# A change to a kernel

A Trainium2 kernel in Tile. Each change is traced through the code before it is run; then its result is given, and at the end why.

## The inputs

From the reference program:

~~~python
D_MODEL = 1024
BATCH = 1
SEQ = 512
DEPTH = 1
DEC_BATCH = 8
DEC_SEQ = 8
PAST_LEN = 1024
PAGE_SIZE = 128
N_HEADS_A = 4
HEAD_DIM_A = 128
WIDTH_A = N_HEADS_A * HEAD_DIM_A
N_HEADS_B = 8
HEAD_DIM_B = 64
WIDTH_B = N_HEADS_B * HEAD_DIM_B
MIX_WIDTH = WIDTH_A + WIDTH_B
CONV_WIDTH = 4
CONV_CH = 3 * WIDTH_A
DELTA_CHUNK = 64
DILATED_PATTERNS = ((128, 1), (512, 4), (2048, 16))
MAX_WINDOW = 2048
Q_BLOCK = 128
D_FF = 4 * D_MODEL
NORM_EPS = 1e-6
SPLIT_SIZES = (3 * WIDTH_A, WIDTH_A, N_HEADS_A, N_HEADS_A, WIDTH_B, WIDTH_B, WIDTH_B)
PROJ_COLS = sum(SPLIT_SIZES)
kernel_name = "hymba_gdn_dilated_swa_step"
_drawn_inputs = setup_inputs
def setup_inputs(seed: int = 0) -> dict:
    key = jax.random.key(seed)
    ks = jax.random.split(key, 20)
    wbuf = min(MAX_WINDOW, PAST_LEN)
    f32 = jnp.float32
    dt = jnp.exp(jax.random.uniform(ks[10], (DEPTH, N_HEADS_A), f32, np.log(1e-3), np.log(1e-1)))
    return {
        "x_prompt": jax.random.normal(ks[0], (BATCH, SEQ, D_MODEL), f32),
        "x_sample": jax.random.normal(ks[1], (DEC_BATCH, DEC_SEQ, D_MODEL), f32),
        "cache_swa_k": jax.random.normal(ks[2], (DEPTH, DEC_BATCH, wbuf, N_HEADS_B, HEAD_DIM_B), f32),
        "cache_swa_v": jax.random.normal(ks[3], (DEPTH, DEC_BATCH, wbuf, N_HEADS_B, HEAD_DIM_B), f32),
        "state_delta": 0.1 * jax.random.normal(ks[4], (DEPTH, DEC_BATCH, N_HEADS_A, HEAD_DIM_A, HEAD_DIM_A), f32),
        "state_conv": jax.random.normal(ks[5], (DEPTH, DEC_BATCH, CONV_WIDTH - 1, CONV_CH), f32),
        "norm1_g": 1.0 + 0.05 * jax.random.normal(ks[6], (DEPTH, D_MODEL), f32),
        "w_in": jax.random.normal(ks[7], (DEPTH, D_MODEL, PROJ_COLS), f32) * D_MODEL ** -0.5,
        "conv_w": jax.random.normal(ks[8], (DEPTH, CONV_WIDTH, CONV_CH), f32) * CONV_WIDTH ** -0.5,
        "a_log": jnp.log(jax.random.uniform(ks[9], (DEPTH, N_HEADS_A), f32, 1.0, 16.0)),
        "dt_bias": dt + jnp.log(-jnp.expm1(-dt)),
        "delta_norm_g": 1.0 + 0.05 * jax.random.normal(ks[11], (DEPTH, HEAD_DIM_A), f32),
        "q_norm_g": 1.0 + 0.05 * jax.random.normal(ks[12], (DEPTH, HEAD_DIM_B), f32),
        "k_norm_g": 1.0 + 0.05 * jax.random.normal(ks[13], (DEPTH, HEAD_DIM_B), f32),
        "w_o": jax.random.normal(ks[14], (DEPTH, MIX_WIDTH, D_MODEL), f32) * MIX_WIDTH ** -0.5,
        "norm2_g": 1.0 + 0.05 * jax.random.normal(ks[15], (DEPTH, D_MODEL), f32),
        "w_up": jax.random.normal(ks[16], (DEPTH, D_MODEL, D_FF), f32) * D_MODEL ** -0.5,
        "w_down": jax.random.normal(ks[17], (DEPTH, D_FF, D_MODEL), f32) * D_FF ** -0.5,
    }
def setup_inputs(seed=0):
    import zlib
    import numpy as np
    out = dict(_drawn_inputs(seed))
    spreads = {}
    factors = {'q_norm_g': 8.0, 'delta_norm_g': 2.756}
    for name, (base, spread) in spreads.items():
        noise = np.random.default_rng([zlib.crc32(name.encode()), seed]).standard_normal(out[name].shape)
        drawn = base * np.exp(spread * noise) if base else spread * noise
        out[name] = __import__('jax').numpy.asarray(drawn.astype(out[name].dtype))
    for name, factor in factors.items():
        out[name] = (out[name] * factor).astype(out[name].dtype)
    return out
~~~

## The kernel

This version passes the check below. Parts that the changes do not touch are left out, as marked.

~~~python
from collections import deque
from contextlib import ExitStack
import numpy as np
import concourse.bass as bass
import concourse.tile as tile
from concourse import mybir
from concourse._compat import with_exitstack
F32 = mybir.dt.float32
F32R = mybir.dt.float32r
AF = mybir.ActivationFunctionType
OP = mybir.AluOpType
AX = mybir.AxisListType
D, SEQ, NB, TS, PAST = 1024, 512, 8, 8, 1024
NT = SEQ + NB * TS
KT = D // 128
HA, DA, HB, DB = 4, 128, 8, 64
CC = 3 * HA * DA
FF = 4 * D
NEG = -1.0e30
EPS = 1e-6
HALF = ((0, 288), (288, 576))
TT = [(0, 128), (128, 128), (256, 128), (384, 128), (512, 64)]
PATTERNS = ((128, 1), (512, 4), (2048, 16))
KROWS = [r for r in range(512) if r % 16 < TS] + list(range(512, PAST))
NK = len(KROWS)
BS = 16
def _lnm(d):
    d = np.asarray(d)
    m = np.zeros(d.shape)
    for w, s in PATTERNS:
        m += (d >= 0) & (d <= w) & (d % s == 0)
    return np.where(m > 0, np.log(np.maximum(m, 1)), NEG).astype(np.float32)
# ... lines 33 to 47 left out
    same = (tok[:, None] // 8) == (tok[None, :] // 8)
# ... lines 49 to 57 left out
_C = _consts()
_PAR = {"g1": KT, "g2": KT, "cw": 48, "dg": 1, "gq": 1, "gk": 1, "al": HA, "dt": HA}
_GROUP = {"sb": "cs", "sbn": "cs", "msel": "cs", "pb": "cf"}
def _offsets():
    off, n = {}, {}
    for k, c in [(k, v.shape[1]) for k, v in _C.items()] + list(_PAR.items()):
        w = "cp" if k in _PAR else _GROUP.get(k, "c")
        off[k] = (w, n.get(w, 0), c)
        n[w] = n.get(w, 0) + c
    return off, n
_OFF, _NC = _offsets()
class Task:
    def __init__(self, gen, t, bias, fill):
        self.gen, self.t, self.bias, self.fill = gen, t, bias, fill
        self.e, self.cond, self.queue, self.fresh, self.marks = None, None, deque(), True, {}
class Flow:
    LAT = {("PE", "DVE"): 200, ("PE", "ACT"): 200, ("DVE", "ACT"): 200, ("DVE", "DVE"): 127,
           ("ACT", "ACT"): 0, ("PE", "PE"): 0, ("POOL", "POOL"): 100}
    def __init__(self):
        self.free = dict.fromkeys(("PE", "ACT", "DVE", "POOL", "SP", "DMA"), 0.0)
        self.tasks, self.cur, self.now, self.steps = [], None, 0.0, 0
    def add(self, gen, bias=0.0, fill=False):
        self.tasks.append(Task(gen, self.now, bias, fill))
    def op(self, e, cost, emit, mark=None):
        self.cur.queue.append((e, cost, emit, self.cur.fresh, mark))
        self.cur.fresh = False
    def do(self, fn):
        self.cur.queue.append((None, 0, fn, False, None))
    def at(self, t):
        c = self.cur
        self.do(lambda: setattr(c, "t", max(c.t, t)))
    def join(self, mark):
        c = self.cur
        self.do(lambda: setattr(c, "t", max(c.t, c.marks[mark])))
    def spawn(self, gen, bias=0.0):
        self.do(lambda: self.add(gen, bias))
    def start(self, c):
        e, _, _, fresh, _ = c.queue[0]
        lat = 150 if e == "SP" else self.LAT.get((c.e, e), 140) if fresh or c.e != e else 0
        return max(self.free[e], c.t if c.fill or c.e is None else c.t + lat)
    def issue(self, c, s):
        e, cost, emit, _, mark = c.queue.popleft()
        emit()
        self.free[e] = t = s + cost
        if e == "SP":
            self.free[e] = s + 525
            self.free["DMA"] = max(self.free["DMA"], s + 1100) + cost
            t = self.free["DMA"] + 1510
        self.now = self.free[e] if c.fill else t
        if mark is None:
            if not c.fill:
                c.t, c.e = t, e
        elif callable(mark):
            mark(t)
        else:
            c.marks[mark] = t
# ... lines 114 to 157 left out
def hymba_step(ctx: ExitStack, tc: tile.TileContext, a):
    nc = tc.nc
    fl = Flow()
    done = set()
    PSUM = bass.MemoryType.PSUM
    cap, live, pools, home = {}, {}, {}, {}
    def klass(pool, name, n, uses):
        cap[name], pools[name], live[name] = n, pool, 0
        for u, m in uses.items():
            cap[u], live[u], home[u] = m, 0, name
    def get(use, shape, name, dt=F32):
        k = home[use]
        free = lambda: live[use] < cap[use] and live[k] < cap[k]
        while not free():
            yield free
        live[use] += 1
        live[k] += 1
        return pools[k].tile(shape, dt, name=name, tag=k, bufs=cap[k])
    def rel(*uses):
        def go():
            for u in uses:
                live[u] -= 1
                live[home[u]] -= 1
        fl.do(go)
    def sig(x):
        fl.do(lambda: done.add(x))
    def size(x):
        n = 1
        for q in x.shape[1:]:
            n *= q
        return n
    on_psum = lambda x: x.tensor.space == PSUM
    ap = lambda x: not isinstance(x, (int, float))
    def mm(out, lhsT, rhs, start, stop, share=1):
        n = size(rhs)
        cost = max(n / 2.4 + 3, 108) if rhs.dtype == F32R else max(n * 4 / 2.4 + 4, 108)
        fl.op("PE", cost / share, lambda: nc.tensor.matmul(out, lhsT, rhs, start=start, stop=stop,
                                                           skip_group_check=True))
    def tr(out, in_, k):
        fl.op("PE", 97, lambda: nc.tensor.transpose(out, in_, ident[:k, :k]))
    def act(out, in_, func=AF.Copy, bias=0.0, scale=1.0, accum=None, mark=None, extra=0):
        cost = (51 if on_psum(in_) else 93) + size(in_) / 1.2 + extra
        cost += (93 if accum is not None else 0) + (93 if ap(bias) or ap(scale) else 0)
        fl.op("ACT", cost, lambda: nc.scalar.activation(out, in_, func, bias=bias, scale=scale,
                                                        accum_out=accum), mark)
    def dve(emit, out, in_, extra=0, fast=False, mark=None):
        fast = fast and not on_psum(out) and not on_psum(in_)
        fl.op("DVE", 68 + size(in_) / (1.92 if fast else 0.96) + extra, emit, mark)
    def tt(out, x, y, op, mark=None):
        dve(lambda: nc.vector.tensor_tensor(out, x, y, op=op), out, x, mark=mark)
    def ts(out, x, s1, s2, op0, op1=None):
        k = {} if op1 is None else {"op1": op1}
        dve(lambda: nc.vector.tensor_scalar(out, x, s1, s2, op0=op0, **k), out, x, 61 if ap(s1) else 0, True)
    def stt(out, x, s, y, op0, op1, mark=None):
        dve(lambda: nc.vector.scalar_tensor_tensor(out, x, s, y, op0=op0, op1=op1), out, x,
            61 if ap(s) else 0, mark=mark)
    def cp(out, x, mark=None):
        dve(lambda: nc.vector.tensor_copy(out, x), out, x, 0, True, mark)
    def red(out, x):
        dve(lambda: nc.vector.tensor_reduce(out, x, axis=AX.X, op=OP.add), out, x)
    def recip(out, x):
        dve(lambda: nc.vector.reciprocal(out, x), out, x, size(x) * 7)
    def reduce2(out, x, y, scale, init, op0, op1, acc):
        dve(lambda: nc.vector.tensor_tensor_reduce(out, x, y, scale, init, op0, op1, accum_out=acc), out, x)
    def add_min(out, x, y, m):
        reduce2(out, x, y, -1.0, NEG * -4.0, OP.add, OP.min, m)
    def dot(out, x, y, acc):
        reduce2(out, x, y, 1.0, 0.0, OP.mult, OP.add, acc)
    def pool_tt(out, x, y, op, mark=None):
        fl.op("POOL", 60 + size(x) / 0.47, lambda: nc.gpsimd.tensor_tensor(out, x, y, op=op), mark)
    def pool_cp(out, x, mark=None):
        fl.op("POOL", 200, lambda: nc.gpsimd.tensor_copy(out, x), mark)
    def pool_set(out, v, mark=None):
        fl.op("POOL", 60 + size(out) / 0.96, lambda: nc.gpsimd.memset(out, v), mark)
    def pow_m_half(out, in_, n, mark=None):
        fl.op("POOL", 300 + 165 * n, lambda: nc.gpsimd.tensor_tensor(
            out, in_, neghalf[:in_.shape[0], :n], op=OP.pow), mark)
    def dma(dst, src, mark=None):
        fl.op("SP", 4 * size(dst) * dst.shape[0] / 360.0, lambda: nc.sync.dma_start(dst, src), mark)
    go_on = lambda t: None
    f = lambda t: t.bitcast(F32)
    cpool = ctx.enter_context(tc.tile_pool(name="consts", bufs=1))
    bpool = ctx.enter_context(tc.tile_pool(name="big", bufs=6))
    kpool = ctx.enter_context(tc.tile_pool(name="mid", bufs=13))
    upool = ctx.enter_context(tc.tile_pool(name="low", bufs=16))
    ppool = ctx.enter_context(tc.tile_pool(name="ps", bufs=8, space=PSUM))
    dram = ctx.enter_context(tc.tile_pool(name="dr", bufs=1, space=bass.MemoryType.DRAM))
    ctx.enter_context(tc.manual_schedule())
    klass(bpool, "B", 6, {"big": 6})
    WR = 3
    klass(kpool, "K", 13, {"wr": WR, "wh": 2, "wl": 2, "kv": 3, "es": 2, "so": 2, "ex": 3, "k": 13})
    klass(upool, "U", 16, {"st": 2, "nat": 7, "sq": 2, "cv": 4, "E": 1, "e": 4, "t": 3, "h1": 8, "rq": 4, "u": 16})
    klass(ppool, "P", 8, {"pa": 7, "x": 2, "g": 3, "s": 2, "sp": 3, "pt": 2, "pv": 1, "d": 3})
    def now(use, shape, name, dt=F32):
        try:
            next(get(use, shape, name, dt))
        except StopIteration as e:
            return e.value
        raise AssertionError(name)
    BIG, MID, ROW = [128, KT, NT], [128, 1040], [128, 612]
    ct = lambda shape, name, dt=F32: cpool.tile(shape, dt, name=name, tag=name, bufs=1)
    ctile = {"cp": ct([128, _NC["cp"]], "cp"), "c": ct([128, _NC["c"]], "c"), "cs": now("k", MID, "cs")}
    C = {k: ctile[w][:, o:o + n] for k, (w, o, n) in _OFF.items() if w in ctile}
    ident, ones = C["ident"], C["ones"]
    GROUPS = (("q1", 260, 4), ("q2", 260, 4), ("k", 512, 2), ("v", 512, 2))
    items, chunk, ready = [], {}, {}
    for g, n, kk in GROUPS:
        for i in range(KT // kk):
            chunk[g, i] = len(items)
            items.append((a["w" + g][i], kk * n))
    for c in range(16):
        chunk["b", c] = len(items)
        items.append((a["wb"][c], 1024))
    for kh in (1, 0):
# ... lines 272 to 278 left out
    for kind, c in order:
        for i in range(4):
            chunk[kind, c, i] = len(items)
            items.append((a["wu"][4 * c + i] if kind == "u" else a["wd"][c, i], 1024))
    raw = {}
    def loader():
        for i, (src, cols) in enumerate(items):
            if i == chunk["o", 1, 1]:
                yield lambda: "prompt_attn" in done
            r = yield from get("wr", MID, "wr")
            dma(r[:, :cols], src, lambda t, i=i, r=r: raw.update({i: (r, t)}))
            yield 0
    def mark(d, k, v):
        c = fl.cur
        fl.do(lambda: d.update({k: (v, c.t)}))
    def splitter():
        for i, (src, cols) in enumerate(items):
            yield lambda: i in raw
            r, t = raw.pop(i)
            h = yield from get("wh", MID, "wh", F32R)
            l = yield from get("wl", MID, "wl", F32R)
            fl.at(t)
            act(h[:, :cols], r[:, :cols])
            tt(l[:, :cols], r[:, :cols], f(h[:, :cols]), OP.subtract)
            mark(ready, i, (h, l))
            rel("wr")
    def take(i):
        if i not in ready:
            yield lambda: i in ready
        w, t = ready.pop(i)
        fl.at(t)
        return w
# ... lines 311 to 321 left out
    cvs = cvt[:, :288].rearrange("p (c t) -> p c t", c=12)
    cvo = cvt[:, 288:].rearrange("p (c t) -> p c t", c=12)
    for t_, v in ((neghalf, -0.5), (var1, 1.0), (ba, 0.0), (qbd, 0.0)):
        nc.gpsimd.memset(t_, v)
    xt, xk = {}, {}
    def load_x():
        dma(ctile["cp"], a["cp"], go_on)
        for k in range(KT):
            dma(xr[:, k], a["xT"][:, k], lambda t, k=k: xt.update({k: t}))
            if k in (1, 5):
                yield 700
        for d, s in ((ctile["c"], "c"), (cvs, "cvs"), (ctile["cs"][:, :_NC["cs"]], "cs")):
            yield 3000
            dma(d, a[s])
            sig(s)
    xs2 = None
    def prep_x():
        nonlocal xs2
        acc = yield from get("st", [128, NT], "acc")
        sq = yield from get("st", [128, NT], "sq")
        xs2 = yield from get("k", [128, 1024], "xs2", F32R)
        xs2 = xs2.rearrange("p (k t) -> p k t", k=KT)
        for k in range(KT):
            yield lambda: k in xt
            fl.at(xt[k])
            g = C["g1"][:, k:k + 1]
            act(xh[:, k], xr[:, k], scale=g)
            stt(xl[:, k], xr[:, k], g, f(xh[:, k]), OP.mult, OP.subtract)
            mark(xk, k, 0)
            for i, x in enumerate((xh, xl)):
                pool_cp(xs2[:, k, i * 64:(i + 1) * 64], f(x[:, k, 512:]), "xs")
            fl.do(lambda k=k, c=fl.cur: xk.update({("s", k): (0, c.marks["xs"])}))
        for k in range(KT):
            s = sq if k else acc
            act(s, xr[:, k], AF.Square)
            if k:
                pool_tt(acc, acc, sq, OP.add)
            yield 0
        p = yield from token_sums(acc)
        moment(var1, p)
        rel("x", "st", "st", "big")
        pow_m_half(rs1, var1, 5)
        yield 0
        stt(rq1, rs1, 1.0 / DB, rs1, OP.mult, OP.mult)
        sig("rs1")
        yield from row_bcast(rbc, rs1)
        sig("rbc")
    def token_sums(src):
        p = yield from get("x", [128, 5], "ssum")
        for t, (o, n) in enumerate(TT):
            mm(p[:n, t:t + 1], src[:, o:o + n], ones[:, 0:1], True, True)
        yield 0
        return p
    def moment(dst, p):
        for r0, r1, c0, c1 in ((0, 128, 0, 4), (0, 64, 4, 5)):
            ts(dst[r0:r1, c0:c1], p[r0:r1, c0:c1], 1.0 / D, EPS, OP.mult, OP.add)
    def row_bcast(dst, src):
        for t0, t1 in ((0, 4), (4, 5)):
            p = yield from get("x", [128, 512], "rowb")
            o0 = TT[t0][0]
            for t in range(t0, t1):
                o, n = TT[t]
                tr(p[:, o - o0:o - o0 + n], src[:n, t:t + 1].to_broadcast([n, 128]), n)
            w = min(512, NT - o0)
            act(dst[:, o0:o0 + w], p[:, :w])
            rel("x")
    nat = {}
    ct4 = lambda shape, name: cpool.tile(shape, F32, name=name, tag=name, bufs=4)
    vn = [now("u", [m, 512], f"vn{t}") for t, (o, m) in enumerate(TT)]
    dv = dram.tile([SEQ, 512], F32, name="dv")
    qkT = now("big", [128, 2, 4, NT], "qkT")
    def take_a(g, t, n, p):
        o, m = TT[t]
        if g in ("q1", "k"):
            nat[g[0], t] = yield from get("nat", [128, 512], "nat")
        if g == "q2":
# ... lines 398 to 459 left out
    def qk_norm(w, t):
        o, m = TT[t]
        x = nat.pop((w, t))
        s = yield from get("sq", [128, 512], "sqn")
        act(s[:m], x[:m], AF.Square)
        ss = ct4([128, 16], "ss")
        yield 0
        red(ss[:m, :8], s[:m].rearrange("p (h d) -> p h d", d=DB))
        rel("sq")
        yield lambda: "rs1" in done
        ts(ss[:m, :8], ss[:m, :8], rq1[:m, t:t + 1], EPS, OP.mult, OP.add)
        pow_m_half(ss[:m, 8:], ss[:m, :8], 8)
        yield 0
        ts(ss[:m, 8:], ss[:m, 8:], rs1[:m, t:t + 1], None, OP.mult)
# ... lines 474 to 494 left out
    def store_k():
        yield lambda: "C" in done
        dma(a["kT"], qkT[:, 1])
        sig("kT")
    units = [(p, i) for p in range(4) for i in range(4)]
    mob, pvs, spb = {}, {}, {}
    live["unit"] = 0
    def prompt_attn():
        yield lambda: all((w, t) in done for w in "qk" for t in range(4)) and "sample_attn" in done
        spb["S"] = yield from get("k", MID, "spb")
        spb["t"] = spb["S"][:, 512:1024]
        dma(spb["t"], a["cf"], go_on)
        for t in range(4):
            vn[t] = yield from get("u", [128, 512], "vp")
            dma(vn[t], dv[TT[t][0]:TT[t][0] + 128], "vp")
        fl.join("vp")
        sig("vp")
        for n in range(len(units)):
            yield lambda: live["unit"] < 3
            live["unit"] += 1
            fl.spawn(unit(n), BU)
            yield 0
    def unit(u):
        p, i = units[u]
        n = (i + 1) * 128
        rows = slice(0, 64), slice(64, 128)
        e = yield from get("ex", MID, "e")
        e = [e[:, h * 512:h * 512 + n] for h in range(2)]
        sm = ct4([128, 2, 4], "sm")
        ps = []
        if u and ("s", u - 1) not in done:
            yield lambda: ("s", u - 1) in done
        for h in range(2):
            ps.append((yield from get("s", [128, 512], "sc")))
        sig(("s", u))
        for h in range(2):
            mm(ps[h][:, :n], qkT[rows[h], 0, p, i * 128:(i + 1) * 128], qkT[rows[h], 1, p, :n], True, True, 2)
        yield 0
        for h in range(2):
            add_min(e[h], ps[h][:, :n], spb["t"][:, 512 - n:], sm[:, h, 0:1])
            rel("s")
            yield 0
        for h in range(2):
            act(e[h], e[h], AF.Exp, sm[:, h, 0:1], -1.0, sm[:, h, 1:2])
        yield 0
        recip(sm[:, :, 2:3], sm[:, :, 1:2])
        xs = []
        for h in range(2):
            ts(e[h], e[h], sm[:, h, 2:3], None, OP.mult)
            yield 0
            if u and ("x", u - 1) not in done:
                yield lambda: ("x", u - 1) in done
            pt = yield from get("pt", [128, 4, 128], "ptp")
            for j in range(i + 1):
                tr(pt[:, j], e[h][:, j * 128:(j + 1) * 128], 128)
            yield 0
            x = yield from get("e", [128, 4, 128], "eT")
            xs.append(x)
            (act if h else cp)(x[:, :i + 1], pt[:, :i + 1])
            rel("pt")
        rel("ex")
        sig(("x", u))
        yield 0
        yield lambda: u == 0 or ("pv", u - 1) in done
        if i == 0:
            pvs[p] = yield from get("pv", [128, 4, 128], "pv")
# ... lines 561 to 577 left out
    def kv_loader():
        for q in range(48):
            bp, r = divmod(q, 12)
            kind, r = divmod(r, 6)
            par, pc = divmod(r, 3)
            x = yield from get("kv", MID, "kv")
            x = x[:, :1024]
            dma(x, a["cv" if kind else "ck"][2 * bp + par, pc], lambda t, x=x: kvq.append((x, t)))
            yield 0
    sbt = ctile["cs"][:, _OFF["sb"][1]:_OFF["sb"][1] + NK + 64]
    def sample_attn():
# ... lines 589 to 593 left out
        def piece(a_):
            yield lambda: len(kvq) > used
            fl.at(kvq[used][1])
            return kvq[used][0].rearrange("p (a k) -> p a k", a=a_)
        for bp in range(4):
            s1 = yield from get("sp", [128, 512], "s1")
            s2 = yield from get("sp", [128, 320], "s2")
            for par in range(2):
                for pc in range(3):
                    x = yield from piece(4)
                    for p in range(4):
                        r = slice(p * 32, p * 32 + 32)
                        dst = s1[r, pc * 256:pc * 256 + 256] if pc < 2 else s2[r, :256]
                        mm(dst, qbd[:, p, 2 * bp + par], x[:, p], par == 0 and pc in (0, 2), False, 4)
                    used += 1
                    rel("kv")
                    yield 0
                for p in range(4):
                    mm(s2[p * 32:p * 32 + 32, 256:320], qbd[:, p, 2 * bp + par], qkT[:, 1, p, 512:], False, False, 4)
            e = yield from get("es", [128, 832], "es")
            sm = ct4([128, 12], "sms")
            cp(sbt[:, NK:], C["sbn"][:, bp * 64:bp * 64 + 64])
            add_min(e[:, :512], s1, sbt[:, :512], sm[:, 0:1])
            add_min(e[:, 512:], s2, sbt[:, 512:], sm[:, 1:2])
            rel("sp", "sp")
            tt(sm[:, 2:3], sm[:, 0:1], sm[:, 1:2], OP.min)
            yield 0
            act(e, e, AF.Exp, sm[:, 2:3], -1.0, sm[:, 3:4])
# ... lines 622 to 639 left out
            for par in range(2):
# ... lines 641 to 649 left out
                for p in range(4):
                    mm(o[p * 32:p * 32 + 32, par], x[:64, 6, p * 32:p * 32 + 32],
                       vn[4][:64, p * 128:(p + 1) * 128], False, False, 4)
            rel("es")
            oc = ct4([128, 64], "oc")
            ts(oc, o[:, 0, :64], sm[:, 5:6], None, OP.mult)
            for q in range(1, 4):
                stt(oc, o[:, q // 2, (q % 2) * 64:(q % 2) * 64 + 64], sm[:, 5 + q:6 + q], oc, OP.mult, OP.add)
            rel("sp")
            yield 0
            pt = yield from get("sp", [128, 128], "ocT")
            tr(pt[:64], oc, 128)
            v = pt[:64].rearrange("d (p a h q) -> d p a h q", p=4, a=2, h=2)
# ... lines 663 to 673 left out
    UW = 604
    def gemm(wh, wl, x_h, x_l, nk, stride, off, after, need=None):
        for hf, (c0, c1) in enumerate(HALF):
            p = yield from get("g", [128, 288], "pg")
            for j in range(nk):
                s = slice(j * stride + off, j * stride + off + 128)
                if need and need(j, hf) not in done:
                    yield lambda: need(j, hf) in done
                mm(p, wh[:, s], x_h[:, j, c0:c1], j == 0, False)
                mm(p, wh[:, s], x_l[:, j, c0:c1], False, False)
                mm(p, wl[:, s], x_h[:, j, c0:c1], False, j == nk - 1)
                yield 0
            fl.spawn(after(hf, p))
# ... lines 687 to 704 left out
    def dest(kind, h):
        if kind < 2:
            return sil["qk"][:, 2 * h + kind]
        return sil["vz"][:, h if kind == 2 else 4 + h]
    def smp(t):
        return t[:, 515:603].rearrange("p (b t) -> p b t", t=11)
    by8 = lambda x: x.rearrange("p (b t) -> p b t", t=TS)
    def conv_in(c, hf, p, u):
        yield lambda: "rbc" in done
        if hf == 0:
            tt(u[:, 3:291], p, rbc[:, :288], OP.mult)
        else:
            tt(u[:, 291:515], p[:, :224], rbc[:, 288:512], OP.mult)
            tt(smp(u)[:, :, 3:], by8(p[:, 224:]), by8(rbc[:, 512:]), OP.mult)
            sig(("u", c))
        rel("g")
    def conv(c, u, y):
        h, kind = divmod(c, 3)
        ct_ = kind * HA + h
        us = smp(u)
        pool_set(u[:, 0:3], 0.0)
        pool_cp(us[:, :, 0:3], cvs[:, ct_].rearrange("p (b t) -> p b t", t=3))
        yield lambda: ("u", c) in done
        w = C["cw"][:, ct_ * 4:ct_ * 4 + 4]
        ts(y[:, :600], u[:, 0:600], w[:, 0:1], None, OP.mult)
        for i in range(1, 4):
            yield 0
            stt(y[:, :600], u[:, i:i + 600], w[:, i:i + 1], y[:, :600], OP.mult, OP.add)
        pool_cp(cvo[:, ct_, 0:3], u[:, 512:515], "cvo")
        pool_cp(cvo[:, ct_, 3:].rearrange("p (b t) -> p b t", t=3), us[:, :, 8:], "cvo")
        yield 0
        act(u[:, :600], y[:, :600], AF.Tanh, scale=0.5)
# ... lines 737 to 742 left out
    def gate_in(h, hf, p):
        c0, c1 = HALF[hf]
        tt(dest(3, h)[:, c0:c1], p, rbc[:, c0:c1], OP.mult)
        rel("g")
        if hf:
            sig(("z", h))
        yield 0
    def gate(h, y):
        yield lambda: ("z", h) in done
        d = dest(3, h)
        act(y[:, :NT], d, AF.Tanh, scale=0.5)
        yield 0
        stt(d, y[:, :NT], 1.0, d, OP.add, OP.mult)
        rel("cv")
        sig(("gate", h))
# ... lines 758 to 766 left out
        act(bet, b3, AF.Tanh, scale=0.5)
# ... lines 768 to 771 left out
        act(t0, t0, AF.Exp, scale=-1.0)
# ... lines 773 to 801 left out
    dl = dram.tile([16, 129, 128], F32, name="dl")
    dT = dram.tile([16, 129, 128], F32, name="dT")
    dU = dram.tile([16, 129, 128], F32, name="dU")
    sl = dram.tile([4, 65, 64], F32, name="sl")
    sU = dram.tile([4, 65, 64], F32, name="sU")
    def dap(t, ap_, off=0):
        return bass.AP(tensor=t.tensor, offset=t.offset + off, ap=ap_)
    def zero_fill():
        yield 25000
        z = yield from get("k", [128, 129], "zero")
        pool_set(z, 0.0)
        yield 0
        for t in (dT, dU):
            dma(dap(t, [[2064, 128], [129, 16], [1, 129]]), z[:, None, :].to_broadcast([128, 16, 129]))
            yield 8000
        dma(dap(sU, [[130, 128], [1, 129]]), z)
        dma(dap(sU, [[130, 128], [1, 1]], 129), z[:, 0:1])
        rel("k")
    def gains():
        yield 2600
        ts(gq8, C["gq"], DB ** -0.5, None, OP.mult)
        ts(dgh, C["dg"], 0.5, None, OP.mult)
    chunks = lambda x: x.rearrange("p (c d) -> p c d", d=128)
    kd, L, Vb, Tm, U, AT, S = ([None] * HA for _ in range(7))
    dx = {}
    ssk, ssq, s1, s2n, sv, rk, tq, brk = (ct([128, HA, 5], n) for n in ("ssk", "ssq", "s1", "s2n", "sv", "rk", "tq", "brk"))
    sso, ro = ct([128, 5, HA], "sso"), ct([128, 5, HA], "ro")
# ... lines 829 to 831 left out
    def head_decay(h):
        yield lambda: "decay" in done
        E = yield from get("E", [128, NT], "E")
# ... lines 835 to 837 left out
        ps = yield from get("x", [64, 64], "pgs")
# ... lines 839 to 888 left out
        fl.do(lambda c=fl.cur: dlt.append(c.marks["dl"]))
# ... lines 890 to 898 left out
        cap.update(g=2, d=5, wr=2)
# ... lines 900 to 917 left out
    def head_tokens(h):
        yield lambda: "C" in done and ("at", h) in done and ("conv", 2, h) in done
        yield lambda: h == 0 or ("vt", h - 1) in done
        qT, kT, vT = sil["qk"][:, 2 * h], sil["qk"][:, 2 * h + 1], sil["vz"][:, h]
        part = lambda x, c: x[:, c * 128:(c + 1) * 128]
        bc = lambda x: x.to_broadcast([128, 4, 128])
        p = yield from get("d", [128, 4, 128], "pvt")
        for c in range(4):
            tr(p[:, c], part(vT, c), 128)
        pss = yield from get("d", [64, 3, 128], "pss")
        for i, x in enumerate((kT, qT, vT)):
            tr(pss[:, i], x[:, 512:], 128)
        yield 0
        tt(Vb[h][:, :4], p, bc(sv[:, h, :4, None]), OP.mult)
        rel("d")
        sig(("vt", h))
        act(kd[h][:64, 4], pss[:, 0], scale=eGl[:64, 4, h:h + 1])
        act(Vb[h][:64, 4], pss[:, 2], scale=sv[:64, h, 4:5])
        scr = yield from get("t", [128, 128], "scr")
        act(scr[:64], pss[:, 1], AF.Square, accum=ssq[:64, h, 4:5])
        rel("d")
        sig(("vs", h))
        yield 0
        p = yield from get("d", [128, 4, 128], "pk")
        for c in range(4):
            tr(p[:, c], part(kT, c), 128)
        yield 0
        tt(kd[h][:, :4], p, bc(eGl[:, :4, h:h + 1]), OP.mult)
        rel("d")
        sig(("vb", h))
        yield 0
        p = yield from get("d", [128, 4, 128], "pq")
        for c in range(4):
            tr(p[:, c], part(qT, c), 128)
        yield 0
        for c in range(4):
            act(scr, p[:, c], AF.Square, accum=ssq[:, h, c:c + 1])
        rel("d", "t")
        ts(tq[:, h], ssq[:, h], 128 * EPS, 512 * EPS * EPS, OP.mult, OP.add)
        sig(("tq", h))
    def substitution(nb, n, src, buf):
        lb, T, Ut, pr = (x.rearrange("p (a b) -> p a b", a=n) for x in buf)
        pool_set(T, 0.0, "T")
# ... lines 961 to 972 left out
    def sub_sample():
        yield lambda: all(("L", h) in done for h in range(HA))
        blocks = [[520, 32], [64, 8], [1, 8]]
        smp = yield from get("u", [64, 512], "smp")
        dx["smp"], dx["Us"] = smp, smp[:, 256:].rearrange("p (h c) -> p h c", h=HA)
        T, Ut = yield from substitution(32, 8, dap(sl, blocks), [smp[:32, i * 64:(i + 1) * 64] for i in range(4)])
        dma(dap(sU, blocks), Ut)
        yield 0
        dma(dx["Us"], dap(sU, [[64, 64], [65 * 64, HA], [1, 64]]))
        sig("Us")
# ... lines 983 to 1006 left out
    def ybufs():
        yield lambda: "C" in done
        for _ in range(2):
            y = yield from get("k", MID, "Y")
            pool_set(y[:, :1024], 0.0)
            fl.do(lambda y=y: YS.append(y))
        yield lambda: all(("U", h) in done for h in range(HA))
        rel("k", "k")
    def levels(h):
# ... lines 1016 to 1022 left out
        for s in (16, 32, 64):
# ... lines 1024 to 1030 left out
            if s < 64:
                y0 = 0 if s == 16 else 512
                Y = chunks(ys[:, y0:y0 + 512])
# ... lines 1034 to 1036 left out
            else:
                Y = yield from get("t", [128, 4, 64], "Y64")
# ... lines 1039 to 1050 left out
            for i, x in enumerate((Uf, Tf)[:2 if s < 64 else 1]):
                d = blk(x, 1 - i)
                tt(d, d, pu[:, i].rearrange("p c (n s) -> p (c n) s", s=s), OP.subtract)
            rel("d")
            yield 0
        fl.do(lambda: YS.append(ys))
        sig(("U", h))
    def chain_end(c, h):
        act(osq(), Vb[h][:, c], AF.Square, accum=sso[:, c, h:h + 1])
        rel("d")
        sig(("o", c, h))
        yield 0
    def chain(h):
        yield lambda: ("U", h) in done and ("vb", h) in done
        qT, kT = sil["qk"][:, 2 * h], sil["qk"][:, 2 * h + 1]
        qs, vv = (dx["qv"][:, i + h * 128:i + h * 128 + 128] for i in (0, 512))
        for c in range(4):
# ... lines 1068 to 1087 left out
            else:
                cp(S[h], p[:, 3])
                cp(o, p[:, 0], "o")
            fl.spawn(chain_end(c, h))
            yield 0
        dma(a["delta_prompt"][h], S[h])
        sig(("chain", h))
    osq = lambda: cpool.tile([128, 128], F32, name="osq", tag="osq", bufs=2)
    def sample_start():
        yield lambda: "C" in done
        kq = yield from get("k", MID, "kq")
        dx["kq"] = kq[:, :1024].rearrange("p (b c) -> p b c", b=NB)
        pool_set(kq[:, :1024], 0.0)
        vbd = yield from get("k", MID, "vbd")
        dx["vbd"] = vbd[:64, :1024].rearrange("p (b v) -> p b v", b=NB)
        sig("ss")
    def chain_sample(h):
        yield lambda: "ss" in done and "Us" in done and ("vs", h) in done
        if h:
            yield lambda: ("cs", h - 1) in done
        qT, kT = sil["qk"][:, 2 * h, 512:], sil["qk"][:, 2 * h + 1, 512:]
        kq, vbd, Us = dx["kq"], dx["vbd"], dx["Us"]
        qs, vv = dx["smp"][:, :128], dx["smp"][:, 128:256]
        SO = yield from get("so", MID, "so")
        SO = SO[:, :1024]
        dma(SO, a["sd"][:, h], "so")
        SO = SO.rearrange("p (b v) -> p b v", b=NB)
        for x, o in ((kT, 0), (qT, 64)):
            d = bass.AP(tensor=kq.tensor, offset=kq.offset + o, ap=[kq.ap[0], [136, NB], [1, TS]])
            cp(d, by8(x))
        yield 0
        fl.join("so")
        p = yield from get("d", [128, 4, 128], "cs")
        for b in range(NB):
            mm(p[:, 0], kq[:, b], SO[:, b], b == 0, b == NB - 1)
        sig(("cs", h))
        o = Vb[h][:64, 4]
        if h:
            yield lambda: ("sn", h - 1) in done
        yield 0
        stt(o, p[:64, 0], s2n[:64, h, 4:5], o, OP.mult, OP.add)
        act(qs, p[64:, 0], mark="qs")
        pool_tt(SO, SO, eGLs[:, :, h:h + 1].to_broadcast([128, NB, 128]), OP.mult, "so")
        yield 0
        mm(p[:64, 2], Us[:, h], o, True, True)
        yield 0
        act(vv, p[:64, 2])
        yield 0
        mm(p[:64, 3], AT[h][:64, 512:], vv, True, True)
        yield 0
        stt(o, qs, eG[:64, 4, h:h + 1], p[:64, 3], OP.mult, OP.add)
        rel("d")
        act(osq()[:64], o, AF.Square, accum=sso[:64, 4, h:h + 1])
        sig(("o", 4, h))
        tt(vbd, vv[:, None, :].to_broadcast([64, NB, 128]),
           C["oh8"][:64, :, None].to_broadcast([64, NB, 128]), OP.mult)
        yield 0
        fl.join("so")
        for i in range(2):
            ps = yield from get("d", [128, 512], "sn")
            mm(ps, kd[h][:64, 4], vbd[:, 4 * i:4 * i + 4], True, True)
            yield 0
            d = SO[:, 4 * i:4 * i + 4]
            tt(d, d, ps.rearrange("p (b v) -> p b v", b=4), OP.add)
            rel("d")
        sig(("sn", h))
        dma(a["delta_sample"][:, h], SO)
        rel("so")
    def head_out(c):
        n = 128 if c < 4 else 64
        yield lambda: all(("o", c, h) in done and ("tq", h) in done for h in range(HA)) and "moa" in dx
        moa = dx["moa"]
        o = dx["VB"][:, c]
        v = ct4([128, HA], "vo")
        stt(v[:n], sso[:n, c], 1.0 / DA, tq[:n, :, c], OP.mult, OP.add)
        pow_m_half(ro[:n, c], v[:n], HA)
        yield 0
# ... lines 1165 to 1171 left out
        cols = slice(c * 128, c * 128 + n)
# ... lines 1173 to 1178 left out
    def after_front():
        yield lambda: all(("conv", k, h) in done and ("gate", h) in done for k in range(3) for h in range(HA))
        dma(a["conv"], cvo)
        rel("u", "u")
    def after_attn():
        yield lambda: all(("attn", p) in done for p in range(4)) and "kT" in done
        for t in range(4):
            dma(a["v_prompt"][TT[t][0]:TT[t][0] + 128], vn[t])
        rel("u", "u", "u", "u", "big")
        sig("prompt_attn")
        dx["moa"] = yield from get("big", [128, 2, 4, NT], "moa", F32R)
    def after_delta():
        yield lambda: all(("chain", h) in done and ("sn", h) in done for h in range(HA))
        rel("k", "k", "k", "k", "u", "u", "u", "u", "u", "big", "big")
        yield lambda: all(("out", c) in done for c in range(5))
        rel("big")
        cap.update(g=6, wr=4, wh=3, wl=3)
        sig("delta")
    h1, hx, st2, rest = [None] * KT, {}, {}, {}
    R2 = ct([128, 5], "R2")
    nc.gpsimd.memset(R2, 1.0)
    def load_res():
        yield lambda: "prompt_attn" in done
        for m in range(KT):
            x = yield from get("h1", [128, NT], "h1")
            dma(x, a["xT"][:, m], lambda t, m=m: rest.update({m: t}))
            h1[m] = x
            sig(("res", m))
            yield 0
# ... lines 1208 to 1220 left out
        act(xh_, x, scale=g)
# ... lines 1222 to 1253 left out
    def stats2():
        yield lambda: all(("sq", m, hf) in done for m in range(8) for hf in range(2))
        p = yield from token_sums(st2["acc"])
        moment(R2, p)
        rel("x")
        recip(R2, R2)
        yield 0
        yield from row_bcast(st2["R"], R2)
        sig("R2b")
    hid = {}
    def relu2(c, i, hf, p):
        yield lambda: "R2b" in done
        c0, c1 = HALF[hf]
        rq = yield from get("rq", [128, 2, 288], "rq")
        r, q = rq[:, 0], rq[:, 1]
        stt(r, p, 0.0, st2["R"][:, c0:c1], OP.max, OP.mult)
        stt(q, p, 0.0, r, OP.max, OP.mult)
        rel("g")
        act(hid[c][:, 0, i, c0:c1], q)
        tt(hid[c][:, 1, i, c0:c1], q, f(hid[c][:, 0, i, c0:c1]), OP.subtract)
        rel("rq")
        sig(("hid", c, i, hf))
    def add_down(m, hf, p, last):
        c0, c1 = HALF[hf]
        tt(h1[m][:, c0:c1], p, h1[m][:, c0:c1], OP.add)
        rel("g")
        if last:
            yield 0
            dma(a["yT"][:, m, c0:c1], h1[m][:, c0:c1])
        yield 0
# ... lines 1284 to 1302 left out
    BU, BC, BS, BL, BA = 0, 0, 0, 0, 0
# ... lines 1304 to 1323 left out
        fl.add(head_tokens(h))
    fl.add(ybufs())
    fl.add(sample_start())
    fl.add(prompt_attn())
    fl.add(after_attn())
    for h in range(HA):
        fl.add(chain(h))
# ... lines 1331 to 1340 left out
def _c(x):
    return np.ascontiguousarray(x)
def _layout(i):
# ... lines 1344 to 1347 left out
    par = {
        "g1": g["norm1_g"][0].reshape(KT, 128).T, "g2": g["norm2_g"][0].reshape(KT, 128).T,
        "cw": g["conv_w"][0].reshape(4, 12, 128).transpose(2, 1, 0).reshape(128, 48),
        "dg": g["delta_norm_g"][0].reshape(128, 1), "gq": np.tile(g["q_norm_g"][0], 2).reshape(128, 1),
        "al": rep(g["a_log"][0], 128), "dt": rep(g["dt_bias"][0], 128),
        "gk": np.tile(g["k_norm_g"][0], 2).reshape(128, 1),
# ... lines 1354 to 1358 left out
    qkva, z, b, a_, qb, kb, vb = np.split(w, np.cumsum([CC, 512, 4, 4, 512, 512]), axis=1)
    qq = np.concatenate([qb, b, a_], axis=1)
    def rows(m, kk):
        return m.reshape(KT // kk, kk, 128, -1).transpose(0, 2, 1, 3).reshape(KT // kk, 128, -1)
    d["wq1"], d["wq2"] = rows(qq[:, :260], 4), rows(qq[:, 260:], 4)
    d["wk"], d["wv"] = rows(kb, 2), rows(vb, 2)
    def cols(m, n):
        k, c = m.shape
        return m.reshape(k // 128, 128, c // n, n).transpose(2, 1, 0, 3).reshape(c // n, 128, -1)
    heads = qkva.reshape(D, 3, HA, DA).transpose(0, 2, 1, 3).reshape(D, CC)
    d["wb"] = cols(np.concatenate([heads, z], axis=1), 128)
    wo = g["w_o"][0]
    d["wo"] = np.stack([cols(wo[:512], 256), cols(wo[512:], 256)], axis=1)
# ... lines 1372 to 1380 left out
_OUT = {
# ... lines 1382 to 1385 left out
def kernel(**inputs):
# ... lines 1387 to 1392 left out
    for name, v in lay.items():
        arrays[f"in_{name}_dram"] = v
        args[name] = nc.dram_tensor(f"in_{name}_dram", v.shape, mybir.dt.from_np(v.dtype),
                                    kind="ExternalInput").ap()
    for name, shape in _OUT.items():
        args[name] = nc.dram_tensor(f"out_{name}_dram", shape, F32, kind="ExternalOutput").ap()
# ... lines 1399 to 1416 left out
~~~

## The check

Each version is built for the chip and then run in the instruction-level simulator with its race detector on. The run must end, and the outputs must be finite and agree with the reference within bounds. A version can fail by a data race, a semaphore race, a deadlock, NaN or inf, wrong values, a read of memory that it has not written, or a refusal by the build. The simulator fills memory that was never written with NaN and refuses most reads of bytes that still belong to an earlier tile. Tile gives a tile its slot at its first write; tiles of one tag take their slots in the order in which the code first writes them, while other ready work may be reordered; a deadlock over slots is found when the kernel is built.

## Change 1, to the kernel above

~~~diff
--- before.py
+++ after.py
@@ -73,9 +73,11 @@
 class Flow:
     LAT = {("PE", "DVE"): 200, ("PE", "ACT"): 200, ("DVE", "ACT"): 200, ("DVE", "DVE"): 127,
            ("ACT", "ACT"): 0, ("PE", "PE"): 0, ("POOL", "POOL"): 100}
+    TICK = 10240 / 3
     def __init__(self):
         self.free = dict.fromkeys(("PE", "ACT", "DVE", "POOL", "SP", "DMA"), 0.0)
         self.tasks, self.cur, self.now, self.steps = [], None, 0.0, 0
+        self.win = [0, 0.0, False]
     def add(self, gen, bias=0.0, fill=False):
         self.tasks.append(Task(gen, self.now, bias, fill))
     def op(self, e, cost, emit, mark=None):
@@ -95,9 +97,17 @@
         e, _, _, fresh, _ = c.queue[0]
         lat = 150 if e == "SP" else self.LAT.get((c.e, e), 140) if fresh or c.e != e else 0
         return max(self.free[e], c.t if c.fill or c.e is None else c.t + lat)
+    def clock(self, s, cost, columns):
+        w = int(s / self.TICK)
+        if w > self.win[0]:
+            self.win = [w, 0.0, self.win[0] == w - 1 and self.win[1] >= 3060]
+        self.win[1] += columns
+        return cost if self.win[2] else max(cost, columns / 1.2)
     def issue(self, c, s):
         e, cost, emit, _, mark = c.queue.popleft()
         emit()
+        if e == "PE":
+            cost = self.clock(s, *cost)
         self.free[e] = t = s + cost
         if e == "SP":
             self.free[e] = s + 525
@@ -189,12 +199,13 @@
     on_psum = lambda x: x.tensor.space == PSUM
     ap = lambda x: not isinstance(x, (int, float))
     def mm(out, lhsT, rhs, start, stop, share=1):
-        n = size(rhs)
-        cost = max(n / 2.4 + 3, 108) if rhs.dtype == F32R else max(n * 4 / 2.4 + 4, 108)
-        fl.op("PE", cost / share, lambda: nc.tensor.matmul(out, lhsT, rhs, start=start, stop=stop,
-                                                           skip_group_check=True))
+        n = size(rhs) * (1 if rhs.dtype == F32R else 4)
+        cost = max(n / 2.4 + 3, 108) if rhs.dtype == F32R else max(n / 2.4 + 4, 160 if n > 64 else 97)
+        cost = cost if share == 1 else cost / share + 15
+        fl.op("PE", (cost, n / share * lhsT.shape[0] / 128),
+              lambda: nc.tensor.matmul(out, lhsT, rhs, start=start, stop=stop, skip_group_check=True))
     def tr(out, in_, k):
-        fl.op("PE", 97, lambda: nc.tensor.transpose(out, in_, ident[:k, :k]))
+        fl.op("PE", (97, 230), lambda: nc.tensor.transpose(out, in_, ident[:k, :k]))
     def act(out, in_, func=AF.Copy, bias=0.0, scale=1.0, accum=None, mark=None, extra=0):
         cost = (51 if on_psum(in_) else 93) + size(in_) / 1.2 + extra
         cost += (93 if accum is not None else 0) + (93 if ap(bias) or ap(scale) else 0)
@@ -224,9 +235,9 @@
     def dot(out, x, y, acc):
         reduce2(out, x, y, 1.0, 0.0, OP.mult, OP.add, acc)
     def pool_tt(out, x, y, op, mark=None):
-        fl.op("POOL", 60 + size(x) / 0.47, lambda: nc.gpsimd.tensor_tensor(out, x, y, op=op), mark)
+        fl.op("POOL", 135 + size(x) / 0.47, lambda: nc.gpsimd.tensor_tensor(out, x, y, op=op), mark)
     def pool_cp(out, x, mark=None):
-        fl.op("POOL", 200, lambda: nc.gpsimd.tensor_copy(out, x), mark)
+        fl.op("POOL", 100 + size(x) / 0.28, lambda: nc.gpsimd.tensor_copy(out, x), mark)
     def pool_set(out, v, mark=None):
         fl.op("POOL", 60 + size(out) / 0.96, lambda: nc.gpsimd.memset(out, v), mark)
     def pow_m_half(out, in_, n, mark=None):
@@ -259,7 +270,7 @@
     ctile = {"cp": ct([128, _NC["cp"]], "cp"), "c": ct([128, _NC["c"]], "c"), "cs": now("k", MID, "cs")}
     C = {k: ctile[w][:, o:o + n] for k, (w, o, n) in _OFF.items() if w in ctile}
     ident, ones = C["ident"], C["ones"]
-    GROUPS = (("q1", 260, 4), ("q2", 260, 4), ("k", 512, 2), ("v", 512, 2))
+    GROUPS = (("q1", 260, 2), ("q2", 260, 4), ("k", 512, 2), ("v", 512, 2))
     items, chunk, ready = [], {}, {}
     for g, n, kk in GROUPS:
         for i in range(KT // kk):
@@ -281,12 +292,16 @@
             chunk[kind, c, i] = len(items)
             items.append((a["wu"][4 * c + i] if kind == "u" else a["wd"][c, i], 1024))
     raw = {}
+    def load_w(i):
+        src, cols = items[i]
+        r = yield from get("wr", MID, "wr")
+        dma(r[:, :cols], src, lambda t: raw.update({i: (r, t)}))
     def loader():
-        for i, (src, cols) in enumerate(items):
+        yield lambda: "x" in done
+        for i in range(3, len(items)):
             if i == chunk["o", 1, 1]:
-                yield lambda: "prompt_attn" in done
-            r = yield from get("wr", MID, "wr")
-            dma(r[:, :cols], src, lambda t, i=i, r=r: raw.update({i: (r, t)}))
+                yield lambda: "prompt_attn" in done or all(("U", h) in done for h in range(HA))
+            yield from load_w(i)
             yield 0
     def mark(d, k, v):
         c = fl.cur
@@ -299,7 +314,8 @@
             l = yield from get("wl", MID, "wl", F32R)
             fl.at(t)
             act(h[:, :cols], r[:, :cols])
-            tt(l[:, :cols], r[:, :cols], f(h[:, :cols]), OP.subtract)
+            on_pool = chunk["b", 0] <= i < chunk["b", 15]
+            (pool_tt if on_pool else tt)(l[:, :cols], r[:, :cols], f(h[:, :cols]), OP.subtract)
             mark(ready, i, (h, l))
             rel("wr")
     def take(i):
@@ -328,11 +344,14 @@
         dma(ctile["cp"], a["cp"], go_on)
         for k in range(KT):
             dma(xr[:, k], a["xT"][:, k], lambda t, k=k: xt.update({k: t}))
-            if k in (1, 5):
-                yield 700
+            if k % 2 == 0 and k < 6:
+                yield from load_w(k // 2)
+        sig("x")
         for d, s in ((ctile["c"], "c"), (cvs, "cvs"), (ctile["cs"][:, :_NC["cs"]], "cs")):
             yield 3000
-            dma(d, a[s])
+            dma(d, a[s], go_on)
+        yield 3000
+        for s in ("c", "cs"):
             sig(s)
     xs2 = None
     def prep_x():
@@ -386,7 +405,7 @@
             act(dst[:, o0:o0 + w], p[:, :w])
             rel("x")
     nat = {}
-    ct4 = lambda shape, name: cpool.tile(shape, F32, name=name, tag=name, bufs=4)
+    small = lambda shape, name, n=4: cpool.tile(shape, F32, name=name, tag=name, bufs=n)
     vn = [now("u", [m, 512], f"vn{t}") for t, (o, m) in enumerate(TT)]
     dv = dram.tile([SEQ, 512], F32, name="dv")
     qkT = now("big", [128, 2, 4, NT], "qkT")
@@ -462,7 +481,7 @@
         x = nat.pop((w, t))
         s = yield from get("sq", [128, 512], "sqn")
         act(s[:m], x[:m], AF.Square)
-        ss = ct4([128, 16], "ss")
+        ss = small([128, 16], "ss", 10)
         yield 0
         red(ss[:m, :8], s[:m].rearrange("p (h d) -> p h d", d=DB))
         rel("sq")
@@ -520,7 +539,7 @@
         rows = slice(0, 64), slice(64, 128)
         e = yield from get("ex", MID, "e")
         e = [e[:, h * 512:h * 512 + n] for h in range(2)]
-        sm = ct4([128, 2, 4], "sm")
+        sm = small([128, 2, 4], "sm", 8)
         ps = []
         if u and ("s", u - 1) not in done:
             yield lambda: ("s", u - 1) in done
@@ -528,7 +547,7 @@
             ps.append((yield from get("s", [128, 512], "sc")))
         sig(("s", u))
         for h in range(2):
-            mm(ps[h][:, :n], qkT[rows[h], 0, p, i * 128:(i + 1) * 128], qkT[rows[h], 1, p, :n], True, True, 2)
+            mm(ps[h][:, :n], qkT[rows[h], 0, p, i * 128:(i + 1) * 128], qkT[rows[h], 1, p, :n], True, True)
         yield 0
         for h in range(2):
             add_min(e[h], ps[h][:, :n], spb["t"][:, 512 - n:], sm[:, h, 0:1])
@@ -550,7 +569,7 @@
             yield 0
             x = yield from get("e", [128, 4, 128], "eT")
             xs.append(x)
-            (act if h else cp)(x[:, :i + 1], pt[:, :i + 1])
+            act(x[:, :i + 1], pt[:, :i + 1])
             rel("pt")
         rel("ex")
         sig(("x", u))
@@ -611,7 +630,7 @@
                 for p in range(4):
                     mm(s2[p * 32:p * 32 + 32, 256:320], qbd[:, p, 2 * bp + par], qkT[:, 1, p, 512:], False, False, 4)
             e = yield from get("es", [128, 832], "es")
-            sm = ct4([128, 12], "sms")
+            sm = small([128, 12], "sms")
             cp(sbt[:, NK:], C["sbn"][:, bp * 64:bp * 64 + 64])
             add_min(e[:, :512], s1, sbt[:, :512], sm[:, 0:1])
             add_min(e[:, 512:], s2, sbt[:, 512:], sm[:, 1:2])
@@ -651,7 +670,7 @@
                     mm(o[p * 32:p * 32 + 32, par], x[:64, 6, p * 32:p * 32 + 32],
                        vn[4][:64, p * 128:(p + 1) * 128], False, False, 4)
             rel("es")
-            oc = ct4([128, 64], "oc")
+            oc = small([128, 64], "oc", 2)
             ts(oc, o[:, 0, :64], sm[:, 5:6], None, OP.mult)
             for q in range(1, 4):
                 stt(oc, o[:, q // 2, (q % 2) * 64:(q % 2) * 64 + 64], sm[:, 5 + q:6 + q], oc, OP.mult, OP.add)
@@ -723,10 +742,10 @@
         ct_ = kind * HA + h
         us = smp(u)
         pool_set(u[:, 0:3], 0.0)
-        pool_cp(us[:, :, 0:3], cvs[:, ct_].rearrange("p (b t) -> p b t", t=3))
+        act(us[:, :, 0:3], cvs[:, ct_].rearrange("p (b t) -> p b t", t=3))
         yield lambda: ("u", c) in done
         w = C["cw"][:, ct_ * 4:ct_ * 4 + 4]
-        ts(y[:, :600], u[:, 0:600], w[:, 0:1], None, OP.mult)
+        act(y[:, :600], u[:, 0:600], scale=w[:, 0:1])
         for i in range(1, 4):
             yield 0
             stt(y[:, :600], u[:, i:i + 600], w[:, i:i + 1], y[:, :600], OP.mult, OP.add)
@@ -1056,7 +1075,7 @@
         fl.do(lambda: YS.append(ys))
         sig(("U", h))
     def chain_end(c, h):
-        act(osq(), Vb[h][:, c], AF.Square, accum=sso[:, c, h:h + 1])
+        act(dx["qv"][:, h * 128:h * 128 + 128], Vb[h][:, c], AF.Square, accum=sso[:, c, h:h + 1])
         rel("d")
         sig(("o", c, h))
         yield 0
@@ -1092,7 +1111,6 @@
             yield 0
         dma(a["delta_prompt"][h], S[h])
         sig(("chain", h))
-    osq = lambda: cpool.tile([128, 128], F32, name="osq", tag="osq", bufs=2)
     def sample_start():
         yield lambda: "C" in done
         kq = yield from get("k", MID, "kq")
@@ -1101,6 +1119,9 @@
         vbd = yield from get("k", MID, "vbd")
         dx["vbd"] = vbd[:64, :1024].rearrange("p (b v) -> p b v", b=NB)
         sig("ss")
+    def sample_end():
+        yield lambda: ("sn", HA - 1) in done
+        rel("k", "k")
     def chain_sample(h):
         yield lambda: "ss" in done and "Us" in done and ("vs", h) in done
         if h:
@@ -1137,7 +1158,7 @@
         yield 0
         stt(o, qs, eG[:64, 4, h:h + 1], p[:64, 3], OP.mult, OP.add)
         rel("d")
-        act(osq()[:64], o, AF.Square, accum=sso[:64, 4, h:h + 1])
+        act(qs, o, AF.Square, accum=sso[:64, 4, h:h + 1])
         sig(("o", 4, h))
         tt(vbd, vv[:, None, :].to_broadcast([64, NB, 128]),
            C["oh8"][:64, :, None].to_broadcast([64, NB, 128]), OP.mult)
@@ -1158,7 +1179,7 @@
         yield lambda: all(("o", c, h) in done and ("tq", h) in done for h in range(HA)) and "moa" in dx
         moa = dx["moa"]
         o = dx["VB"][:, c]
-        v = ct4([128, HA], "vo")
+        v = small([128, HA], "vo", 5)
         stt(v[:n], sso[:n, c], 1.0 / DA, tq[:n, :, c], OP.mult, OP.add)
         pow_m_half(ro[:n, c], v[:n], HA)
         yield 0
@@ -1189,7 +1210,7 @@
         dx["moa"] = yield from get("big", [128, 2, 4, NT], "moa", F32R)
     def after_delta():
         yield lambda: all(("chain", h) in done and ("sn", h) in done for h in range(HA))
-        rel("k", "k", "k", "k", "u", "u", "u", "u", "u", "big", "big")
+        rel("k", "k", "u", "u", "u", "u", "u", "big", "big")
         yield lambda: all(("out", c) in done for c in range(5))
         rel("big")
         cap.update(g=6, wr=4, wh=3, wl=3)
@@ -1324,6 +1345,7 @@
         fl.add(head_tokens(h))
     fl.add(ybufs())
     fl.add(sample_start())
+    fl.add(sample_end())
     fl.add(prompt_attn())
     fl.add(after_attn())
     for h in range(HA):
@@ -1360,7 +1382,7 @@
     qq = np.concatenate([qb, b, a_], axis=1)
     def rows(m, kk):
         return m.reshape(KT // kk, kk, 128, -1).transpose(0, 2, 1, 3).reshape(KT // kk, 128, -1)
-    d["wq1"], d["wq2"] = rows(qq[:, :260], 4), rows(qq[:, 260:], 4)
+    d["wq1"], d["wq2"] = rows(qq[:, :260], 2), rows(qq[:, 260:], 4)
     d["wk"], d["wv"] = rows(kb, 2), rows(vb, 2)
     def cols(m, n):
         k, c = m.shape
~~~

### Trace

1. Hunks in order.
- `Flow`: `TICK`, `win`, `clock`; `issue` unpacks a PE cost pair.
- `mm`, `tr`, `pool_tt`, `pool_cp`: modelled costs only.
- `GROUPS` q1 goes from kk 4 to 2, and `_layout` "wq1" follows (use `wr`).
- `load_w` is new. `load_x` loads items 0 to 2, `loader` starts at 3 behind "x", and its later gate gains an alternative.
- `splitter`: the `l` half of the "b" items moves to Pool.
- `load_x` tail: `go_on` marks, and sig("cvs") goes.
- `ct4` becomes `small`: ss 10, sm 8, sms 4, oc 2, vo 5.
- `unit`: eT copies go to ACT. `conv`: one copy and the first tap go to ACT.
- `osq` is removed; squares land in `dx["qv"]` and `dx["smp"]`.
- `sample_end` releases two `k`; `after_delta` releases two fewer.

2. Cost pair: is every PE cost a pair? `mm` queues `(cost, n / share * lhsT.shape[0] / 128)` and `tr` queues `(97, 230)`. `issue` calls `self.clock(s, *cost)` only if `e == "PE"`, before `s + cost`. `start` ignores the cost. First trip: window 0, `win[2]` False, so the cost is the larger of the two numbers. A later window replaces the list with three fields. `run` and `advance` are partly left out. The effect is on emission order only.

3. q1 chunks: `rows(qq[:, :260], 2)` has shape (4, 128, 520), and the `items` loop runs `range(8 // 2)`, taking four slices of 2*260 = 520 columns. MID is 1040 wide. `fl.op` emits `dma(r[:, :520], src)` with equal shapes. The consumer `proj_a` is left out; `GROUPS` carries the new kk.

4. Loads: at k = 0, 2, 4 `load_w(0)`, `load_w(1)`, `load_w(2)` run, so items 0, 1, 2 each load once. `wr` has cap 3, so the third get succeeds with no release. At k = 6 the test `k < 6` is false. `sig("x")` queues behind the eighth x load, and `loader` then starts at 3. Could loader need something load_x needs? Item 3 needs one `rel("wr")` from `splitter`, which pops `raw[0]` first, needing only `wh` and `wl`. In K at that time: cs, qbd, xs2, three wr, two wh, two wl, ten of 13. In `load_w`, `i` and `r` are locals of each call, so the lambda keeps its own pair. No cycle.

5. `load_x` tail: "c" is signalled after three DMAs and a further pause. `do` queues the signal behind the emitted `dma`, so any reader gated by "c" or "cs" is traced after the write, and Tile adds the completion wait. Does someone wait for "cvs"? Printed `conv` does not; hidden lines are not judged. `conv` now reads `cvs` by `act`, with the same lack of a gate as before. The `cvs` load is emitted two 3000 pauses after x. The "b" items are traced behind all q1, q2, k and v chunks, 4+2+4+4 = 14 items, each with its own load and split, so the printed order of `items` puts the load well ahead.

6. Later loader gate: opening on all ("U", h) lets `wr` fill while attention runs. Can K lock up? Weight tiles take at most 2+2+2 with `wr=2`. ybufs frees its two after U. Standing: six weights, spb, kq, vbd, qv: 10 of 13. `so` and `ex` compete for three; `chain_sample` frees `so` itself, its PSUM from "d", and `unit` frees `ex` itself. Neither waits for the weights. No ring of waits appears in the printed lines.

7. Pool subtraction: `pool_tt(l, r, f(h), OP.subtract)`, all three in SBUF (K tiles). The Trainium skill's PSUM page bars GpSimd from PSUM; none is here. `mark(ready, ...)` follows in the queue and `rel("wr")` is after it. Both pool and vector forms receive the same F32R output view. The Pool op's order against the ACT write of h is a tracked dependency.

8. conv: `act(us[:, :, 0:3], ...)` writes 128 x 8 x 3, matching the cvs view. `act(y[:, :600], u[:, 0:600], scale=w[:, 0:1])` reads columns 0..599. Who writes them? 0..2 by `pool_set`, 3..514 by both halves, 515.. by the 8 blocks of 11: three history columns from the new act plus eight from `conv_in`. The gate is ("u", c), signalled after the second half. A per-partition scale with Copy is already the form of `xh`. The three stt taps follow in the same generator.

9. Unit: `act(x[:, :i + 1], pt[:, :i + 1])` reads PSUM fp32, writes SBUF: legal on ScalarE, and it touches the whole range that the transposes filled.

10. `small`: "oc" falls to two. In `sample_attn` the bp trip ends its use with `tr(pt[:64], oc, 128)`; at bp = 2 the slot of bp = 0 has its last reader already traced. ss 10 equals two kinds times five token tiles; vo 5 equals five `head_out` tasks. Space: ss +384, sm +128, vo about +32, oc -512, osq -1024 bytes per partition: shrinks. Every printed ct4 call is renamed.

11. Sample scratch: `qs` is dx["smp"][:, :128], 64 partitions. `act(qs, o, AF.Square, ...)` follows `stt(o, qs, ...)` in one generator, so the read comes first. Could head h+1 write qs earlier? Its write is behind ("sn", h), signalled later than the square. Closed; `o` is also 64 x 128.

12. Prompt scratch: `chain_end(c, h)` writes `dx["qv"][:, h*128 : h*128+128]`, exactly chain h's `qs`. Question: can chunk c+1's qs write be traced before chunk c's square, whose output would then replace qs before it is read? Chain spawns the square and only then yields. The new task has `e` None, so its start is max(free ACT, now) with no latency; chunk c+1 must first pass through hidden steps before reaching a qs write. With ACT idle the square is first. With ACT backed up, both starts may equal free ACT, and the tie rule is in `run`, left out, as are chain's middle lines. The hazard is possible, not shown.

13. Same scratch at the end: ("chain", h) may be signalled before the c = 3 square is issued, so `after_delta` may drop the count of qv early. Tile holds the slot until the last accessor, so no foreign bytes are hit; a stall would need all 13 slots taken in that gap. "out" still waits for ("o", 3, h), emitted after the square.

14. `sample_end`: ("sn", 3) follows heads 0..3 in order, and the last reads of kq and vbd precede it. Two releases there plus two in `after_delta` match the old four.

15. Forecast: no certain fault appears. The riskiest access is the square into `dx["qv"]`; what supports it is `fl.spawn(chain_end(c, h))` ahead of the yield, with a start that has no added latency. A leftover chance of wrong values stays on the hidden tie rule. A pass is expected.

Verdict before the run: it passes the check (chance of passing: 66 in 100).

### Result

The version passed the check.

## Why change 1 passed

A near version deadlocked:

~~~text
DeadlockException: Deadlock detected!
Tile ss_546 (needed by I-555, InstTensorReduce from kernel.py::217) is waiting for a slot of tag 'ss' (without tag= or offset=, a tile's tag is its name) of pool 'consts' (bufs=4); all of that tag's slots are held by ss_435, ss_457, ss_477, ss_496.
If the tiles on a line above must be live at the same time, raise bufs= for their tag or give some of them another tag.
  line 1406, in kernel: with _tile.TileContext(nc) as tc:
~~~

From that version to this one (the hunks that bear on the fault; 19 others are left out):

~~~diff
--- before.py
+++ after.py
@@ -394,5 +406,5 @@
             rel("x")
     nat = {}
-    ct4 = lambda shape, name: cpool.tile(shape, F32, name=name, tag=name, bufs=4)
+    small = lambda shape, name, n=4: cpool.tile(shape, F32, name=name, tag=name, bufs=n)
     vn = [now("u", [m, 512], f"vn{t}") for t, (o, m) in enumerate(TT)]
     dv = dram.tile([SEQ, 512], F32, name="dv")
@@ -470,5 +482,5 @@
         s = yield from get("sq", [128, 512], "sqn")
         act(s[:m], x[:m], AF.Square)
-        ss = ct4([128, 16], "ss")
+        ss = small([128, 16], "ss", 10)
         yield 0
         red(ss[:m, :8], s[:m].rearrange("p (h d) -> p h d", d=DB))
~~~

The place most likely to break was the `ss` tag in `qk_norm`. Each task first writes its tile in `red(ss[:m, :8], ...)`, then parks at `yield lambda: "rs1" in done`. The tile is read again only after that, first by `ts` and `pow_m_half`. Parked tasks therefore keep their slots, and `Flow` holds back only uses counted by `get`. `ct4` tiles are not counted, and `nat` at 7 would still admit more than four.

The near version had four slots. The message names `ss_546`, needed by I-555, an `InstTensorReduce`, with all four slots held. That is a fifth `red` emitted before an earlier holder finished. Likely it stood on the Vector queue ahead of work that leads to "rs1", such as `moment`, or ahead of the parked `ts`, so no slot could come free; the message does not name that pair.

`small([128, 16], "ss", 10)` gives a slot to each of q and k times the five entries of `TT`, if each is normed once (the spawning lines are left out). No emission order can then run out. The rule comes from the message and the code.

The kernel before change 1 also had four; likely its modelled timing kept fewer tasks parked. Change 1 alters those costs and load order. The near version has no program for a chip.

The trace in hindsight. Step 2 is false in a detail: a PE cost outside a warm window is not the larger of the two queued numbers, since `clock` returns `max(cost, columns / 1.2)`, about 192 for the pair `(97, 230)`. Step 1 is loose: `i < chunk["b", 15]` leaves the last "b" item on the Vector engine. Neither slip bears on the result. Step 10 decided it, but only by a count: "ss 10 equals two kinds times five token tiles" is right, yet the step never says that tasks park on "rs1" while holding a slot, which is why four failed. Step 2 says the cost change acts "on emission order only" and stops there, although emission order is what can exhaust an uncounted tag. Recounted: 6 more `ss` tiles of 64 bytes are 384, `oc` loses 512 and `osq` 1024.

Steps 12 and 13 rested on left-out lines of `chain` and `run`. Steps 3, 5 and 6 also leaned on unseen code. The pass settles these doubts for the emitted schedule in the simulator; other schedules are not run.

To carry over. When a change alters modelled costs or load order in a kernel with a fixed emission order, count for each uncounted tag how many tiles can be first written before a shared gate opens, and compare that with its `bufs`.
